# Attention output moved to the spare columns of the score PSUM tensor, with the attention tail of stages 1 and 2 rescheduled on PE, ACT and DVE

A Trainium2 kernel in raw Bass, reviewed for correctness before it was run.

## The reference

~~~python
import jax, jax.numpy as jnp
from jax import lax
import numpy as np
D_MODEL = 2048
BATCH = 1
SEQ = 256
DEPTH = 1
CHUNK = 64
EPS = 1e-6
RET_HEADS = 8
RET_QK_DIM = D_MODEL // 16
RET_V_DIM = D_MODEL // 8
RET_QK_WIDTH = RET_HEADS * RET_QK_DIM
RET_V_WIDTH = RET_HEADS * RET_V_DIM
ROPE_BASE = 10000.0
ATT_HEAD_DIM = 64
ATT_Q_HEADS = D_MODEL // ATT_HEAD_DIM
ATT_KV_HEADS = ATT_Q_HEADS // 8
ATT_Q_WIDTH = ATT_Q_HEADS * ATT_HEAD_DIM
ATT_KV_WIDTH = ATT_KV_HEADS * ATT_HEAD_DIM
ATT_WINDOW = 128
WIN_CHUNKS = ATT_WINDOW // CHUNK
SPLITS = (RET_QK_WIDTH, RET_QK_WIDTH, RET_V_WIDTH, RET_V_WIDTH, ATT_Q_WIDTH, ATT_KV_WIDTH, ATT_KV_WIDTH)
IN_WIDTH = sum(SPLITS)
N_BRANCHES = 2
D_FF = 4 * D_MODEL
kernel_name = "hybrid_retention_swa_sink_gated_block"
def rms_norm(x, g):
    xf = x.astype(jnp.float32)
    y = xf * lax.rsqrt(jnp.mean(xf * xf, axis=-1, keepdims=True) + EPS)
    return (y * g.astype(jnp.float32)).astype(x.dtype)
def rotary(t, pos):
    half = t.shape[-1] // 2
    inv = ROPE_BASE ** (-jnp.arange(half, dtype=jnp.float32) / half)
    ang = pos[:, None] * inv[None, :]
    cos = jnp.cos(ang)[None, :, None, :]
    sin = jnp.sin(ang)[None, :, None, :]
    tf = t.astype(jnp.float32)
    t1, t2 = tf[..., :half], tf[..., half:]
    return jnp.concatenate([t1 * cos - t2 * sin, t1 * sin + t2 * cos], axis=-1)
def retention_chunkwise(q, k, v):
    b, s, h, dk = q.shape
    dv = v.shape[-1]
    nc = s // CHUNK
    log_gamma = jnp.log1p(-jnp.exp2(-5.0 - jnp.arange(h, dtype=jnp.float32)))
    qc = q.astype(jnp.float32).reshape(b, nc, CHUNK, h, dk)
    kc = (k.astype(jnp.float32) * dk ** -0.5).reshape(b, nc, CHUNK, h, dk)
    vc = v.astype(jnp.float32).reshape(b, nc, CHUNK, h, dv)
    pos = jnp.arange(CHUNK, dtype=jnp.float32)
    intra_decay = jnp.exp(log_gamma[:, None, None] * jnp.abs(pos[:, None] - pos[None, :]))
    scores = jnp.einsum('bnihd,bnjhd->bnhij', qc, kc) * intra_decay
    intra = jnp.einsum('bnhij,bnjhe->bnihe', scores, vc)
    k_decay = jnp.exp(log_gamma[:, None] * (CHUNK - 1 - pos)[None, :])
    kv = jnp.einsum('bnjhd,hj,bnjhe->nbhde', kc, k_decay, vc)
    chunk_decay = jnp.exp(log_gamma * CHUNK)[:, None, None]
    def step(state, kv_n):
        return state * chunk_decay + kv_n, state
    init = jnp.zeros((b, h, dk, dv), jnp.float32)
    _, states = lax.scan(step, init, kv)
    q_decay = jnp.exp(log_gamma[:, None] * (pos + 1.0)[None, :])
    inter = jnp.einsum('bnihd,hi,nbhde->bnihe', qc, q_decay, states)
    return (intra + inter).reshape(b, s, h, dv)
def sliding_window_gqa_sinks(q, k, v, sinks):
    b, s, hq, dh = q.shape
    hkv = k.shape[2]
    g = hq // hkv
    nc = s // CHUNK
    prev = WIN_CHUNKS - 1
    qc = q.reshape(b, nc, CHUNK, hkv, g, dh)
    def windows(t):
        tp = jnp.pad(t.reshape(b, nc, CHUNK, hkv, dh), ((0, 0), (prev, 0), (0, 0), (0, 0), (0, 0)))
        return jnp.concatenate([tp[:, i:i + nc] for i in range(WIN_CHUNKS)], axis=2)
    kw, vw = windows(k), windows(v)
    logits = jnp.einsum('bnqhgd,bnkhd->bhgnqk', qc, kw).astype(jnp.float32) * (dh ** -0.5)
    key_chunk = jnp.arange(nc)[:, None] - prev + jnp.arange(WIN_CHUNKS * CHUNK)[None, :] // CHUNK
    valid = (key_chunk >= 0)[:, None, :]
    logits = jnp.where(valid, logits, -jnp.inf)
    sink = sinks.astype(jnp.float32).reshape(hkv, g)[None, :, :, None, None, None]
    m = jnp.maximum(jnp.max(logits, axis=-1, keepdims=True), sink)
    p = jnp.exp(logits - m)
    p = p / (jnp.sum(p, axis=-1, keepdims=True) + jnp.exp(sink - m))
    out = jnp.einsum('bhgnqk,bnkhd->bnqhgd', p.astype(v.dtype), vw)
    return out.reshape(b, s, hq * dh)
def setup_inputs(seed: int = 0) -> dict:
    key = jax.random.key(seed)
    ks = jax.random.split(key, 14)
    f32 = jnp.float32
    def w(k, shape, fan_in):
        return jax.random.normal(k, shape, f32) * (fan_in ** -0.5)
    def gain(k, shape):
        return 1.0 + 0.02 * jax.random.normal(k, shape, f32)
    return {
        "x": jax.random.normal(ks[0], (BATCH, SEQ, D_MODEL), f32),
        "norm_mix_g": gain(ks[1], (DEPTH, D_MODEL)),
        "w_in": w(ks[2], (DEPTH, D_MODEL, IN_WIDTH), D_MODEL),
        "ret_norm_g": gain(ks[3], (DEPTH, RET_V_WIDTH)),
        "attn_sinks": 0.5 * jax.random.normal(ks[4], (DEPTH, ATT_Q_HEADS), f32),
        "w_ret_branch": w(ks[5], (DEPTH, RET_V_WIDTH, D_MODEL), RET_V_WIDTH),
        "w_attn_branch": w(ks[6], (DEPTH, ATT_Q_WIDTH, D_MODEL), ATT_Q_WIDTH),
        "w_gate": w(ks[7], (DEPTH, D_MODEL, N_BRANCHES * D_MODEL), D_MODEL),
        "w_out": w(ks[8], (DEPTH, D_MODEL, D_MODEL), D_MODEL),
        "norm_ffn_g": gain(ks[9], (DEPTH, D_MODEL)),
        "w_up": w(ks[10], (DEPTH, D_MODEL, D_FF), D_MODEL),
        "w_down": w(ks[11], (DEPTH, D_FF, D_MODEL), D_FF),
        "norm_final_g": gain(ks[12], (D_MODEL,)),
    }
def reference(x, norm_mix_g, w_in, ret_norm_g, attn_sinks, w_ret_branch, w_attn_branch,
              w_gate, w_out, norm_ffn_g, w_up, w_down, norm_final_g):
    b, s, _ = x.shape
    pos = jnp.arange(s, dtype=jnp.float32)
    offsets = np.cumsum(SPLITS)[:-1].tolist()
    for l in range(DEPTH):
        h = rms_norm(x, norm_mix_g[l])
        proj = jnp.einsum('bsd,de->bse', h, w_in[l])
        rq, rk, rv, rg, aq, ak, av = jnp.split(proj, offsets, axis=-1)
        rq = rotary(rq.reshape(b, s, RET_HEADS, RET_QK_DIM), pos)
        rk = rotary(rk.reshape(b, s, RET_HEADS, RET_QK_DIM), pos)
        ret = retention_chunkwise(rq, rk, rv.reshape(b, s, RET_HEADS, RET_V_DIM))
        ret = ret * lax.rsqrt(jnp.mean(ret * ret, axis=-1, keepdims=True) + EPS)
        ret = ret.reshape(b, s, RET_V_WIDTH) * ret_norm_g[l].astype(jnp.float32)
        ret = (jax.nn.silu(rg.astype(jnp.float32)) * ret).astype(x.dtype)
        y_ret = jnp.einsum('bse,ed->bsd', ret, w_ret_branch[l])
        att = sliding_window_gqa_sinks(aq.reshape(b, s, ATT_Q_HEADS, ATT_HEAD_DIM),
                                       ak.reshape(b, s, ATT_KV_HEADS, ATT_HEAD_DIM),
                                       av.reshape(b, s, ATT_KV_HEADS, ATT_HEAD_DIM),
                                       attn_sinks[l])
        y_att = jnp.einsum('bse,ed->bsd', att, w_attn_branch[l])
        gates = jax.nn.sigmoid(jnp.einsum('bsd,de->bse', h, w_gate[l]).astype(jnp.float32))
        g_ret, g_att = jnp.split(gates, N_BRANCHES, axis=-1)
        merged = (g_ret * y_ret.astype(jnp.float32) + g_att * y_att.astype(jnp.float32)).astype(x.dtype)
        x = x + jnp.einsum('bsd,de->bse', merged, w_out[l])
        h2 = rms_norm(x, norm_ffn_g[l])
        u = jnp.square(jax.nn.relu(jnp.einsum('bsd,df->bsf', h2, w_up[l])))
        x = x + jnp.einsum('bsf,fd->bsd', u, w_down[l])
    return rms_norm(x, norm_final_g)
_drawn_inputs = setup_inputs
def setup_inputs(seed=0):
    import zlib
    import numpy as np
    out = dict(_drawn_inputs(seed))
    spreads = {}
    factors = {'norm_mix_g': 3.837,
     'ret_norm_g': 22.49,
     'attn_sinks': 195.07,
     'norm_ffn_g': 11.478,
     'norm_final_g': 24.535}
    for name, (base, spread) in spreads.items():
        noise = np.random.default_rng([zlib.crc32(name.encode()), seed]).standard_normal(out[name].shape)
        drawn = base * np.exp(spread * noise) if base else spread * noise
        out[name] = __import__('jax').numpy.asarray(drawn.astype(out[name].dtype))
    for name, factor in factors.items():
        out[name] = (out[name] * factor).astype(out[name].dtype)
    return out
~~~

## The kernel before

This version passed the check below.

Parts that the change does not touch are left out, as marked.

~~~python
import concourse.bass as bass
from concourse import mybir
from contextlib import ExitStack
import numpy as np
P = 128
D = 2048
S = 256
TILES = S // P
COLS = 512
KCH = D // P
UNITS = 8
UCH = KCH // UNITS
SQ = 32
LOADS = 4
GROUPS = D // COLS
GCH = COLS // P
EPS = 1e-6
CHUNK = 64
NCHUNK = S // CHUNK
RET_HEADS = 8
RET_QK = D // 16
RET_V = D // 8
ATT_D = 64
KV_HEADS = 4
RET_COLS = S + (S - P)
ATT_SCALE = ATT_D ** -0.5
OFF_RQK = 0
OFF_RV = 2 * RET_HEADS * RET_QK
OFF_RG = OFF_RV + D
OFF_AQ = OFF_RG + D
OFF_AKV = OFF_AQ + D
SMALL = P + 2 * TILES * (RET_QK // 2) + 4 * KCH
KEYS = [(0, CHUNK, 0), (0, 2 * CHUNK, 0), (CHUNK, 2 * CHUNK, 1), (2 * CHUNK, 2 * CHUNK, 2)]
class Block:
# ... lines 35 to 44 left out
    def unit(self, u):
        return self.number * UNITS + (u + 1)
    def part(self, u):
        return self.number * UNITS + (u - 1)
    def low(self, u):
        if self.ffn:
            return self.number * DVE_UNITS + (u + -1 + FFN * (UNITS - DVE_UNITS))
        return self.part(u)
def later(n):
    return not (type(n) is int and n == 0)
class Steps:
# ... lines 56 to 69 left out
LAST = 68
FFN = 37
DVE_UNITS = 6
ACT_COLS, DVE_COLS = 768, 640
WARM_UP = 10
OWN_STAGE1, OWN_STAGE2, OWN_STAGE3, OWN_STAGE4 = 17, 1, 1, 1
def build(nc, x, x_t, w_in, w_ret, w_att, w_gate, w_out, w_up, w_down, g_fin,
          small_c, decay_c, out):
    f32, f32r = mybir.dt.float32, mybir.dt.float32r
    ALU, ACT, AX = mybir.AluOpType, mybir.ActivationFunctionType, mybir.AxisListType
    ds = bass.ds
    ctx = ExitStack()
    with ctx:
        here = [(nc.sbuf_base + 63) // 64 * 64]
        def place(name, shape, dt, at=None):
            size = int(np.prod(shape[1:])) * 4
            if at is None:
# ... lines 87 to 89 left out
        def sem(name):
            return ctx.enter_context(nc.semaphore(name))
        K = 1024
# ... lines 93 to 140 left out
        qkT = place("qkT", [P, 2 * RET_HEADS, S], f32, at_c)
        qT = place("qT", [P, NCHUNK, 4, CHUNK], f32, at_c + 16 * K)
        keys = place("keys", [P, S], f32, at_c + 20 * K)
        decay = place("decay", [P, RET_HEADS, RET_COLS], f32, at_c + 16 * K)
# ... lines 145 to 149 left out
        prob = place("prob", [P, 4, P], f32, at_m + 10 * K)
        probT = place("probT", [P, 4, P], f32, at_m + 12 * K)
        acc = [ctx.enter_context(nc.psum_tensor(f"acc{i}", [P, TILES, COLS], f32)) for i in range(2)]
        tps = ctx.enter_context(nc.psum_tensor("tps", [P, GCH, S], f32))
        sps = ctx.enter_context(nc.psum_tensor("sps", [P, 4, P], f32))
        pps = ctx.enter_context(nc.psum_tensor("pps", [P, 4, P], f32))
        flat = "p a b -> p (a b)"
        rs_ps = [sps[:].rearrange(flat), pps[:].rearrange(flat)]
        score = tps[:].rearrange("p (h x) e -> p h (x e)", h=2)[:, :, 0:2 * P].rearrange("p h (m n) -> p h m n", n=P)
        out_ps = tps[:].rearrange("p (i t) e -> p i t e", t=TILES)
        raw_full = [sem(f"raw_full{s}") for s in range(LOADS)]
        hi_ready, lo_ready, unit_done = sem("hi_ready"), sem("lo_ready"), sem("unit_done")
        low_set, low_full = sem("low_set"), sem("low_full")
        evacuated = [sem("evacuated0"), sem("evacuated1")]
        xt_full = [sem(f"xt_full{u}") for u in range(UNITS)]
        first_full, second_full, third_full, x_full = sem("first_full"), sem("second_full"), sem("third_full"), sem("x_full")
        xt_gained, xt_hi = sem("xt_gained"), sem("xt_hi")
        half_hi, half_lo = sem("half_hi"), sem("half_lo")
        warm = sem("warm")
        gmix_full, const_full, fin_full = sem("gmix_full"), sem("const_full"), sem("fin_full")
        decay_full = sem("decay_full")
        xres_full = [sem(f"xres_full{j}") for j in range(GROUPS)]
        r_full, r_placed = sem("r_full"), sem("r_placed")
        turned_1 = sem("turned_1")
        group_keys = sem("group_keys")
# ... lines 175 to 180 left out
        pow_ready, rstd_ready = sem("pow_ready"), sem("rstd_ready")
        keys_ready, vshift, vst_ready, rope_ready = sem("keys_ready"), sem("vshift"), sem("vst_ready"), sem("rope_ready")
        s_full, negm_ready, exp_done, p_ready = sem("s_full"), sem("negm_ready"), sem("exp_done"), sem("p_ready")
        pt_full, pt_ready, av_full, att_hi, att_lo = sem("pt_full"), sem("pt_ready"), sem("av_full"), sem("att_hi"), sem("att_lo")
        kst_ready, rs_full, ptr_ready = sem("kst_ready"), sem("rs_full"), sem("ptr_ready")
        rssq_ready, rms_ready, rpow_ready, ret_ready = sem("rssq_ready"), sem("rms_ready"), sem("rpow_ready"), sem("ret_ready")
# ... lines 187 to 192 left out
        T_K, T_Q = 0, 1
# ... lines 194 to 198 left out
        spare = [a[:].rearrange("p (k n) s -> p k (n s)", n=COLS // S) for a in (ta_hi, ta_lo)]
        def last_slot(part, u):
            ring = (whi, wlo)[part]
            return ring[:, u * UCH:(u + 1) * UCH, :] if u < UNITS // 2 else spare[part][:, u * UCH - KCH // 2:(u + 1) * UCH - KCH // 2, :]
# ... lines 203 to 219 left out
        def _(sp):
# ... lines 221 to 254 left out
            for at in (slice(0, gmix_at.start), slice(gmix_at.stop, SMALL)):
                sp.dma_start(small[:, at], small_c[:, at]).then_inc(const_full, 16)
            sp.wait_ge(unit_done, 1)
            for s in range(2):
# ... lines 259 to 312 left out
        def _(pe):
            def gemm(B, hi, lo, u0, u1):
                for u in range(u0, u1):
                    if u == 0 and B.reused:
# ... lines 317 to 319 left out
                    if by_dma:
                        pe.wait_ge(low_full, B.before * 16 + 32)
                        pe.wait_ge(hi_ready, B.part(u))
                    elif not halves:
                        pe.wait_ge(lo_ready, B.low(u))
                    for kk in range(UCH):
# ... lines 326 to 329 left out
                        for t in range(TILES):
                            tok = slice(t * P, (t + 1) * P)
                            for n, (a, b) in enumerate(((hi, whi[:, slot, :]), (hi, low), (lo, whi[:, slot, :]))):
                                last = nc.tensor.matmul(paired(acc[B.parity][:, t, :]), a[:, k, tok], halves_in_turn(b),
                                                        start=(k == 0 and n == 0), stop=(k == KCH - 1 and n == 2))
                    last.then_inc(unit_done, 1)
            def scores(g, c):
                n = g * NCHUNK + c
                if c == 0:
                    pe.wait_ge(turned_1, g + (T_Q + 1))
                    pe.wait_ge(group_keys, g + 1)
                if later(n):
                    pe.wait_ge(exp_done, n)
                k0, kn, _ = KEYS[c]
                for m in range(2):
                    for h in range(2):
                        part = slice(h * 64, h * 64 + 64)
                        last = nc.tensor.matmul(score[:, h, m, 0:kn], qT[part, c, 2 * m:2 * m + 2, :].rearrange("p a n -> p (a n)"),
                                                keys[part, k0:k0 + kn], start=True, stop=True)
                last.then_inc(s_full, 1)
            def prob_transposes(g, c):
                n = g * NCHUNK + c
                pe.wait_ge(p_ready, n + 1)
                if later(n):
                    pe.wait_ge(att_lo, n)
                for pair in range(4):
                    last = nc.tensor.transpose(pps[:, pair, :], prob[:, pair, :], ident)
                last.then_inc(pt_full, 1)
            def rope_transposes(half):
                for m in range(2):
                    for t in range(TILES):
                        at = (half * 2 + m) * P
                        last = nc.tensor.transpose(sps[:, 2 * m + t, :], buf[1][:, t, at:at + P], ident)
                last.then_inc(r_full, 1)
            def attend(g, c):
                if c == 0:
                    pe.wait_ge(vst_ready, g + 1)
                pe.wait_ge(pt_ready, g * NCHUNK + c + 1)
                for h in range(2):
                    part = slice(h * 64, h * 64 + 64)
                    last = nc.tensor.matmul(pps[part, 2 * h:2 * h + 2, :].rearrange(flat), vst[:, KEYS[c][2], part],
                                            probT[:, 2 * h:2 * h + 2, :].rearrange(flat), start=True, stop=True)
                last.then_inc(av_full, 1)
            pe.wait_ge(warm, 1)
            for _ in range(WARM_UP):
                nc.tensor.matmul(pps[:, 0, :], mix[:, 0, 0:P], mix[:, 0, 0:P], start=True, stop=True)
            for k in range(UCH):
                pe.wait_ge((first_full, second_full)[k], 16)
                pe.wait_ge(xt_gained, k + 1)
                for t in range(TILES):
                    last = nc.tensor.matmul(paired(acc[0][:, t, :]), gained[:, k, t * P:(t + 1) * P], halves_in_turn(raw[:, k, :]),
                                            start=(k == 0), stop=False)
            last.then_inc(unit_done, 1)
            for u in range(1, UNITS):
                pe.wait_ge(hT_ready, u)
                gemm(Block(0), ta_hi, ta_lo, u, u + 1)
            pe.wait_ge(hT_ready, UNITS)
            def tail_a(g, B, hi, lo):
                gemm(B, hi, lo, 0, 1)
                attend(g, 0)
                gemm(B, hi, lo, 1, 4)
                prob_transposes(g, 1)
                scores(g, 2)
                gemm(B, hi, lo, 4, 5)
                attend(g, 1)
                pe.wait_ge(rope_ready, g + 1)
                rope_transposes(0)
                gemm(B, hi, lo, 5, 7)
                prob_transposes(g, 2)
                scores(g, 3)
                pe.wait_ge(r_placed, g * 2 + 1)
                rope_transposes(1)
                gemm(B, hi, lo, 7, 8)
                attend(g, 2)
            def stage1(j, first):
                A, R = Block(B1, 2, j), Block(B1 + 1, 2, j)
                if first:
                    gemm(A, ta_hi, ta_lo, 0, 8)
                    pe.wait_ge(const_full, 32)
                else:
                    tail_a(j - 1, A, ta_hi, ta_lo)
                gemm(R, ta_hi, ta_lo, 0, 3)
                if not first:
                    prob_transposes(j - 1, 3)
                gemm(R, ta_hi, ta_lo, 3, 4)
                if not first:
                    attend(j - 1, 3)
                gemm(R, ta_hi, ta_lo, 4, 5)
                scores(j, 0)
                gemm(R, ta_hi, ta_lo, 5, 8)
                prob_transposes(j, 0)
                scores(j, 1)
            stage1(0, True)
            with pe.Fori(1, 4) as j:
                stage1(j, False)
            tail_a(3, Block(B2), ta_hi, ta_lo)
            gemm(Block(B2 + 1), tb_hi, tb_lo, 0, 3)
            prob_transposes(3, 3)
            gemm(Block(B2 + 1), tb_hi, tb_lo, 3, 4)
            attend(3, 3)
            gemm(Block(B2 + 1), tb_hi, tb_lo, 4, 6)
            pe.wait_ge(att_lo, 16)
            gemm(Block(B2 + 1), tb_hi, tb_lo, 6, 8)
            with pe.Fori(1, 4) as j:
                gemm(Block(B2, 2, j), ta_hi, ta_lo, 0, 8)
                gemm(Block(B2 + 1, 2, j), tb_hi, tb_lo, 0, 8)
            def stage3(j, first):
                V, G = Block(B3, 2, j), Block(B3 + 1, 2, j)
                gemm(V, ta_hi, ta_lo, 0, 8)
                gemm(G, ta_hi, ta_lo, 0, 2)
                pe.wait_ge(kst_ready, j + 1)
                if not first:
                    pe.wait_ge(ptr_ready, j * 2)
                for i in range(2):
                    q = qkT[:, ds(j * 2 + i, 1), :].rearrange("p a n -> p (a n)")
                    nc.tensor.matmul(rs_ps[i][:, 0:S], kst[:, i, 0:P], q, start=True, stop=True)
                    nc.tensor.matmul(rs_ps[i][:, S:RET_COLS], kst[:, i, P:S],
                                     qkT[:, ds(j * 2 + i, 1), P:S].rearrange("p a n -> p (a n)"),
                                     start=True, stop=True).then_inc(rs_full, 1)
                gemm(G, ta_hi, ta_lo, 2, 5)
                pe.wait_ge(evacuated[1], V.turn + 1)
                pe.wait_ge(ptr_ready, j * 2 + 2)
                if not first:
                    pe.wait_ge(ret_read, j)
                for i in range(2):
                    v = [buf[0][:, t, i * RET_V:(i + 1) * RET_V] for t in range(TILES)]
                    nc.tensor.matmul(out_ps[:, i, 0, :], ptr[:, i, 0:P], v[0], start=True, stop=True)
                    nc.tensor.matmul(out_ps[:, i, 1, :], ptr[:, i, P:S], v[0], start=True, stop=False)
                    last = nc.tensor.matmul(out_ps[:, i, 1, :], ptr[:, i, S:RET_COLS], v[1], start=False, stop=True)
                last.then_inc(ret_full, 1)
# ... lines 460 to 482 left out
            def stage6(q, first, last=False):
                B = [Block(B6 + i, 8, q) for i in range(8)]
# ... lines 485 to 523 left out
        def _(act):
            def split(B, u0, u1):
                for u in range(u0, u1):
# ... lines 527 to 533 left out
                    nc.scalar.activation(whi[:, s:s + UCH, :], raw[:, u * UCH:(u + 1) * UCH, :],
                                         ACT.Copy).then_inc(hi_ready, 1)
            def negated(B):
                if B.ffn:
                    act.wait_ge(raw_full[LOADS - 1], B.number * 16 + 16)
                    act.wait_ge(unit_done, B.number * UNITS)
                    nc.scalar.activation(low4[:], raw[:, DVE_UNITS * UCH:KCH, :], ACT.Copy, scale=-1.0).then_inc(low_set, 1)
            def scaled(B, dst, func, scale):
                act.wait_ge(unit_done, B.unit(UNITS - 1))
# ... lines 543 to 545 left out
            def hi_from_turned(turn, dst, g):
                act.wait_ge(t_full, turn + 1)
                nc.scalar.activation(dst[:, ds(g * GCH, GCH), :], turned, ACT.Copy).then_inc(t_hi, 1)
            def hi_from_gained(turn, src, dst, g):
                act.wait_ge(t_free, turn + 1)
                nc.scalar.activation(dst[:, ds(g * GCH, GCH), :], src[:].rearrange("p t (k n) -> p (t k) n", n=S),
                                     ACT.Copy).then_inc(t_hi, 1)
            def exps(g, c):
                n = g * NCHUNK + c
                kn = KEYS[c][1]
                act.wait_ge(negm_ready, n + 1)
                if c:
# ... lines 558 to 561 left out
                nc.scalar.activation(es[:], esd[:], ACT.Exp).then_inc(exp_done, 1)
            def probs_out(g, c):
                n = g * NCHUNK + c
                act.wait_ge(pt_full, n + 1)
                if c:
                    act.wait_ge(av_full, n)
                nc.scalar.activation(probT[:], pps[:], ACT.Copy).then_inc(pt_ready, 1)
            def attended_hi(g, c):
                act.wait_ge(av_full, g * NCHUNK + c + 1)
                v = pps[:].rearrange("p (h m) (a q) -> p h (m a) q", h=2, a=2)
                for h in range(2):
                    part = slice(h * 64, h * 64 + 64)
                    last = nc.scalar.activation(tb_hi[part, ds(g * GCH, GCH), c * CHUNK:(c + 1) * CHUNK],
                                                v[part, h], ACT.Copy)
                last.then_inc(att_hi, 1)
            act.dma_start(small[:, gmix_at], small_c[:, gmix_at]).then_inc(gmix_full, 16)
            w = w_in[0:COLS, OFF_AKV:OFF_AKV + COLS].rearrange("(k p) n -> p k n", p=P)
            act.dma_start(raw[:, 0:1, :], w[:, 0:1, :]).then_inc(first_full, 16)
            act.wait_ge(warm, 1)
            nc.scalar.activation(negm[:], mix[:, 0, 0:4], ACT.Copy)
            B = Block(0)
            def hi_of_x(u):
                act.wait_ge(xt_full[u], 16)
                for k in range(u * UCH, (u + 1) * UCH):
                    last = nc.scalar.activation(ta_hi[:, k, :], xt[:, k, :], ACT.Copy, scale=gmix[:, k:k + 1])
                last.then_inc(xt_hi, 1)
            act.wait_ge(gmix_full, 16)
            hi_of_x(1)
            act.wait_ge(raw_full[0], 16)
            for k in range(UCH, 2 * UCH):
                nc.scalar.activation(whi[:, k, :], raw[:, k, :], ACT.Copy).then_inc(half_hi, 1)
            for u in range(2, UNITS):
                hi_of_x(u)
                split(B, u, u + 1)
            hi_of_x(0)
            def tail_a(g, B):
                split(B, 0, 1)
                exps(g, 0)
                split(B, 1, 4)
                probs_out(g, 0)
                split(B, 4, 5)
                exps(g, 1)
                attended_hi(g, 0)
                split(B, 5, 8)
                probs_out(g, 1)
            def tail_r(g, B):
                split(B, 0, 1)
                exps(g, 2)
                attended_hi(g, 1)
                split(B, 1, 3)
                probs_out(g, 2)
                split(B, 3, 4)
                exps(g, 3)
                attended_hi(g, 2)
            def stage1(j, first):
                A, R = Block(B1, 2, j), Block(B1 + 1, 2, j)
                if first:
                    split(A, 0, 4)
                    act.wait_ge(x_full, 16)
                    for t in range(TILES):
                        if t:
                            act.wait_ge(ssq_ready, t)
                        nc.scalar.activation(junk[:], xin[:, t, :], ACT.Square, accum_out=ssq[:, t:t + 1]).then_inc(ssq_ready, 1)
# ... lines 625 to 631 left out
                    for t, e in twice:
                        last = nc.scalar.activation(kd[:, t, :, e, :], kv[t][:, 0], ACT.Copy, scale=rstd[:, t:t + 1])
                    last.then_inc(keys_ready, 1)
                    for t, e in twice:
                        last = nc.scalar.activation(vd[:, 2 * t, :, e, :], kv[t][:, 1], ACT.Copy, scale=rstd[:, t:t + 1])
                    last.then_inc(evacuated[0], 1)
                    split(A, 6, 8)
                    split(R, 0, 4)
                else:
                    tail_a(j - 1, A)
                    tail_r(j - 1, R)
                    act.wait_ge(turned_1, j + T_Q)
                scaled(A, buf[0], ACT.Copy, rstd).then_inc(evacuated[1], 1)
                split(R, 4, 7)
                if not first:
                    probs_out(j - 1, 3)
                split(R, 7, 8)
                if not first:
                    attended_hi(j - 1, 3)
            stage1(0, True)
            with act.Fori(1, 4) as j:
                stage1(j, False)
            tail_a(3, Block(B2))
            tail_r(3, Block(B2 + 1))
            act.wait_ge(r_placed, 8)
            scaled(Block(B2), buf[2], ACT.Tanh, rstd_half).then_inc(evacuated[1], 1)
            split(Block(B2 + 1), 4, 7)
            probs_out(3, 3)
            split(Block(B2 + 1), 7, 8)
            attended_hi(3, 3)
            with act.Fori(1, 4) as j:
                G, A = Block(B2, 2, j), Block(B2 + 1, 2, j)
                split(G, 0, 8)
                split(A, 0, 4)
                act.wait_ge(evacuated[0], A.turn)
                scaled(G, buf[2], ACT.Tanh, rstd_half).then_inc(evacuated[1], 1)
                split(A, 4, 8)
# ... lines 669 to 682 left out
            def stage3(j, first):
                V, G = Block(B3, 2, j), Block(B3 + 1, 2, j)
                if first:
                    split(V, 0, 8)
                    act.wait_ge(r_placed, 8)
                else:
                    tail3(j - 1, V)
                    act.wait_ge(rs_full, j * 2)
                nc.scalar.activation(kst[:], qkT[:, ds(j * 2 + RET_HEADS, 2), :], ACT.Copy).then_inc(kst_ready, 1)
                split(G, 0, 2)
                if not first:
                    hi_from_gained(j + (T_STAGE3 - 1), buf[2], tb_hi, j - 1)
                split(G, 2, 4)
                if not first:
                    act.wait_ge(ret_full, j)
                scaled(V, buf[0], ACT.Copy, rstd).then_inc(evacuated[1], 1)
                split(G, 4, 8)
            stage3(0, True)
            with act.Fori(1, 4) as j:
                stage3(j, False)
            def stage4(j, first):
                G, R = Block(B4, 2, j), Block(B4 + 1, 2, j)
# ... lines 705 to 728 left out
            for j in range(GROUPS + 1):
                B = Block(B5 + j)
# ... lines 731 to 743 left out
            def stage6(q, first, last=False):
                B = [Block(B6 + i, 8, q) for i in range(8)]
# ... lines 746 to 772 left out
            def split_last(B):
                for u in range(UNITS):
                    if u % 2 == 0:
                        act.wait_ge(raw_full[u // 2], B.number * 16 + 16)
                    if u < UNITS // 2:
                        act.wait_ge(unit_done, B.unit(u - 4))
                    nc.scalar.activation(last_slot(0, u), raw[:, u * UCH:(u + 1) * UCH, :], ACT.Copy).then_inc(hi_ready, 1)
            def scaled_relu(B):
                scaled(B, buf[0], ACT.Relu, rstd2).then_inc(evacuated[B.parity], 1)
# ... lines 782 to 797 left out
        def _(dve):
            V_ = nc.vector
            mine = Steps(own)
            def split(B, u0, u1):
                for u in range(u0, min(u1, DVE_UNITS) if B.ffn else u1):
                    dve.wait_ge(hi_ready, B.part(u))
                    s = u * UCH % (KCH // 2)
                    V_.tensor_tensor(wlo[:, s:s + UCH, :], raw[:, u * UCH:(u + 1) * UCH, :],
                                     whi[:, s:s + UCH, :].bitcast(f32), ALU.subtract).then_inc(lo_ready, 1)
            pieces = [(i, o) for i in range(0, P, SQ) for o in range(0, P, SQ)]
            def turn(src, dst, n0, n1, done=None):
# ... lines 809 to 834 left out
            def gain(turn, dst, gains, g):
                dve.wait_ge(t_full, turn + 1)
                gsl = gains[:, ds(g * GCH, GCH)].unsqueeze(2).to_broadcast([P, GCH, S])
                V_.tensor_tensor(dst[:].rearrange("p t (k n) -> p (t k) n", n=S), turned, gsl, ALU.mult).then_inc(t_free, 1)
            def lo_from_gained(n, src, hi, lo, g, done):
                dve.wait_ge(t_hi, n)
                V_.tensor_tensor(lo[:, ds(g * GCH, GCH), :], src[:].rearrange("p t (k n) -> p (t k) n", n=S),
                                 hi[:, ds(g * GCH, GCH), :].bitcast(f32), ALU.subtract).then_inc(done, 1)
            def lo_from_turned(n, hi, lo, g):
                dve.wait_ge(t_hi, n)
                V_.tensor_tensor(lo[:, ds(g * GCH, GCH), :], turned, hi[:, ds(g * GCH, GCH), :].bitcast(f32),
                                 ALU.subtract).then_inc(t_free, 1)
            V_.memset(mix[:, 0, 0:P], 0.0).then_inc(warm, 1)
            dve.wait_ge(gmix_full, 16)
            B = Block(0)
# ... lines 850 to 859 left out
            for k in range(UCH, 2 * UCH):
                dve.wait_ge(half_hi, k - UCH + 1)
                V_.tensor_tensor(wlo[:, k, :], raw[:, k, :], whi[:, k, :].bitcast(f32), ALU.subtract).then_inc(half_lo, 1)
            for u in range(2, UNITS):
                lo_of_x(u, u)
# ... lines 865 to 867 left out
            for a in range(2):
                for h in range(2):
                    there = nsink[a * 64:(a + 1) * 64, :].rearrange("p (g h m) -> p g h m", h=2, m=2)[:, :, h, :]
                    here_ = sink[h * 64:(h + 1) * 64, :].rearrange("p (g m a) -> p g m a", m=2, a=2)[:, :, :, a]
                    mine.step(V_.tensor_scalar(there, here_, -1.0, None, ALU.mult))
            def maxima(g, c):
                n = g * NCHUNK + c
                dve.wait_ge(s_full, n + 1)
                if later(n):
                    dve.wait_ge(exp_done, n)
                mine.step(V_.tensor_reduce(mx[:].rearrange("p (h m) -> p h m", h=2), score[:, :, :, 0:KEYS[c][1]], AX.X, ALU.max))
                mine.wait(dve)
                mine.step(V_.scalar_tensor_tensor(negm[:], mx[:], -ATT_SCALE, nsink[:, ds(g * 4, 4)], ALU.mult, ALU.min))
                mine.wait(dve)
                V_.tensor_tensor(esd[:], negm[:], nsink[:, ds(g * 4, 4)], ALU.subtract).then_inc(negm_ready, 1)
            def normalise(g, c):
                n = g * NCHUNK + c
                kn = KEYS[c][1]
                dve.wait_ge(exp_done, n + 1)
                mine.step(V_.tensor_tensor(den[:], sums[:], es[:], ALU.add))
                mine.wait(dve)
                mine.step(V_.reciprocal(rden[:], den[:]))
                if c == 0:
                    mine.step(V_.memset(prob[:, :, kn:P], 0.0))
                mine.wait(dve)
                V_.tensor_tensor(prob[:, :, 0:kn], prob[:, :, 0:kn], rden[:].unsqueeze(2).to_broadcast([P, 4, kn]),
                                 ALU.mult).then_inc(p_ready, 1)
            def attended_lo(g, c):
                dve.wait_ge(att_hi, g * NCHUNK + c + 1)
                v = pps[:].rearrange("p (h m) (a q) -> p h (m a) q", h=2, a=2)
                for h in range(2):
                    part = slice(h * 64, h * 64 + 64)
                    at = (part, ds(g * GCH, GCH), slice(c * CHUNK, (c + 1) * CHUNK))
                    last = V_.tensor_tensor(tb_lo[at], v[part, h], tb_hi[at].bitcast(f32), ALU.subtract)
                last.then_inc(att_lo, 1)
            def rotate(g, B):
                dve.wait_ge(unit_done, B.unit(UNITS - 1))
                half = RET_QK // 2
                v = acc[B.parity][:].rearrange("p t (h x d b) -> p t x b h d", x=2, d=half, b=2)
                cos, sin = [[roper[:, a, t].unsqueeze(1).unsqueeze(2).to_broadcast([P, 2, 2, half]) for t in range(TILES)]
                            for a in range(2)]
                o = buf[1][:].rearrange("p t (h x d) -> p t h x d", x=2, d=half)
                tmp = [b[:].rearrange("p t (h d) -> p t h d", d=half)[:, :, 4 * i:4 * i + 4, :]
                       for b in (buf[2], buf[3]) for i in range(2)]
                for t in range(TILES):
                    part = [a[:, t].rearrange("p (b h) d -> p b h d", b=2) for a in tmp]
                    V_.tensor_tensor(part[0], v[:, t, 0], cos[t], ALU.mult)
                    V_.tensor_tensor(part[1], v[:, t, 1], sin[t], ALU.mult)
                    V_.tensor_tensor(part[2], v[:, t, 1], cos[t], ALU.mult)
                    last = V_.tensor_tensor(part[3], v[:, t, 0], sin[t], ALU.mult)
                last.then_inc(evacuated[B.parity], 1)
                dve.wait_ge(turned_1, g + T_Q)
                dve.wait_ge(evacuated[B.parity], B.turn + 1)
                V_.tensor_tensor(o[:, :, :, 0, :], tmp[0], tmp[1], ALU.subtract)
                V_.tensor_tensor(o[:, :, :, 1, :], tmp[2], tmp[3], ALU.add).then_inc(rope_ready, 1)
            def place_rope(g, half):
                dve.wait_ge(r_full, g * 2 + (half + 1))
                V_.tensor_copy(qkT[:, ds(g * 4 + 2 * half, 2), :], sps[:].rearrange("p (m t) n -> p m (t n)", t=TILES)).then_inc(r_placed, 1)
            def tail_a(g, B, R):
                split(B, 0, 1)
                normalise(g, 0)
                split(B, 1, 4)
                maxima(g, 1)
                rotate(g, R)
                split(B, 4, 6)
                normalise(g, 1)
                attended_lo(g, 0)
                split(B, 6, 8)
                maxima(g, 2)
                place_rope(g, 0)
            def tail_r(g, B):
                split(B, 0, 1)
                normalise(g, 2)
                attended_lo(g, 1)
                place_rope(g, 1)
                split(B, 1, 3)
                maxima(g, 3)
                split(B, 3, 4)
                normalise(g, 3)
                attended_lo(g, 2)
            def stage1(j, first):
                A, R = Block(B1, 2, j), Block(B1 + 1, 2, j)
                if first:
                    split(A, 0, 5)
                    dve.wait_ge(ssq_ready, 2)
                    V_.tensor_scalar(msq[:, 0:2], ssq[:], 1.0 / D, EPS, ALU.mult, ALU.add).then_inc(ms_ready, 1)
                    dve.wait_ge(pow_ready, 1)
                    V_.tensor_scalar(rstd_half[:], rstd[:], 0.5, None, ALU.mult).then_inc(rstd_ready, 1)
                    split(A, 5, 6)
# ... lines 957 to 968 left out
                    turn(by_chunk(buf[1][:]), to_tokens(kT[:]), 12, 16, turned_1)
                    split(R, 1, 4)
                else:
                    tail_a(j - 1, A, Block(B1 + 1, 2, j - 1))
                    tail_r(j - 1, R)
                dve.wait_ge(evacuated[1], A.turn + 1)
                turn(by_chunk(buf[0][:]), to_queries, 0, 5)
                split(R, 4, 5)
                turn(by_chunk(buf[0][:]), to_queries, 5, 16, turned_1)
                split(R, 5, 8)
                if not first:
                    attended_lo(j - 1, 3)
                maxima(j, 0)
            stage1(0, True)
            mine_at = OWN_STAGE1
            with dve.Fori(1, 4) as j:
                mine.enter_loop(j, 1, mine_at)
                stage1(j, False)
            mine.leave_loop(3, mine_at)
            def gate(B):
                dve.wait_ge(evacuated[1], B.turn + 1)
                mine.step(V_.tensor_scalar(buf[2][:], buf[2][:], 0.5, 0.5, ALU.mult, ALU.add))
            def gated_attention(j):
                B = Block(B2 + 1, 2, j)
                dve.wait_ge(unit_done, B.unit(UNITS - 1))
                mine.wait(dve)
                V_.tensor_tensor(by_half_tiles(mix[:, :, ds(j * COLS, COLS)]), by_half_tiles(buf[2][:]), unpaired_tiles(acc[0][:]),
                                 ALU.mult).then_inc(evacuated[0], 1)
            tail_a(3, Block(B2), Block(B2 - 1))
            tail_r(3, Block(B2 + 1))
            split(Block(B2 + 1), 4, 5)
            gate(Block(B2))
            split(Block(B2 + 1), 5, 8)
            attended_lo(3, 3)
            with dve.Fori(1, 4) as j:
                mine.enter_loop(j, 1, OWN_STAGE2)
                split(Block(B2, 2, j), 0, 4)
                gated_attention(j - 1)
                split(Block(B2, 2, j), 4, 8)
                split(Block(B2 + 1, 2, j), 0, 5)
                gate(Block(B2, 2, j))
                split(Block(B2 + 1, 2, j), 5, 8)
            mine.leave_loop(3, OWN_STAGE2)
            def tail3(j, B):
# ... lines 1013 to 1026 left out
                dve.wait_ge(evacuated[0], Block(B3 + 1, 2, j).turn + 1)
                V_.scalar_tensor_tensor(buf[3][:].rearrange(flat), buf[2][:].rearrange(flat), 1.0,
                                        buf[3][:].rearrange(flat), ALU.add, ALU.mult).then_inc(gated_ready, 1)
                split(B, 4, 5)
                dve.wait_ge(gated_ready, j + 1)
# ... lines 1032 to 1045 left out
            def stage3(j, first):
                V, G = Block(B3, 2, j), Block(B3 + 1, 2, j)
# ... lines 1048 to 1064 left out
            def merge(j):
                B = Block(B4 + 1, 2, j)
# ... lines 1067 to 1073 left out
            def stage4(j, first):
                G, R = Block(B4, 2, j), Block(B4 + 1, 2, j)
# ... lines 1076 to 1101 left out
            for j in range(GROUPS + 1):
                B = Block(B5 + j)
# ... lines 1104 to 1127 left out
            def stage6(q, first, last=False):
                B = [Block(B6 + i, 8, q) for i in range(8)]
# ... lines 1130 to 1148 left out
            def split_last(B):
                for u in range(UNITS):
                    dve.wait_ge(hi_ready, B.part(u))
                    V_.tensor_tensor(last_slot(1, u), raw[:, u * UCH:(u + 1) * UCH, :],
                                     last_slot(0, u).bitcast(f32), ALU.subtract).then_inc(lo_ready, 1)
            stage6(0, True)
            with dve.Fori(1, 3) as q:
# ... lines 1156 to 1180 left out
        def _(pool):
# ... lines 1182 to 1190 left out
            for g in range(KV_HEADS):
                if g:
                    pool.wait_ge(s_full, g * NCHUNK)
                nc.gpsimd.tensor_copy(keys[:], kT[:, g, :]).then_inc(group_keys, 1)
                if g:
                    pool.wait_ge(av_full, g * NCHUNK)
                nc.gpsimd.tensor_copy(vst[:], vwin[:, :, g, :]).then_inc(vst_ready, 1)
            for j in range(4):
                pool.wait_ge(rms_ready, j + 1)
# ... lines 1200 to 1220 left out
def kernel(x, norm_mix_g, w_in, ret_norm_g, attn_sinks, w_ret_branch, w_attn_branch, w_gate, w_out,
# ... lines 1222 to 1239 left out
    for name, a in given.items():
        arrays["in_" + name] = np.ascontiguousarray(a)
        args[name] = nc.dram_tensor("in_" + name, a.shape, mybir.dt.float32, kind="ExternalInput").ap()
    out = nc.dram_tensor("out_0", (S, D), mybir.dt.float32, kind="ExternalOutput").ap()
# ... lines 1244 to 1247 left out
~~~

## The change

The attended values used to share the `pps` bank with the transposed probabilities, so each chunk's transposes had to wait until the previous chunk's output had been split into high and low parts. The change puts the attended values into the columns of `tps` that `score` leaves unused. `prob_transposes` then only needs the previous `pt_ready`, and `attend` takes over the `att_lo` wait. The small attention steps are then regrouped between longer gemm runs, and the high and low evacuations and the rope placement move later so that PE stalls less.

~~~diff
--- before.py
+++ after.py
@@ -155,8 +155,9 @@
         pps = ctx.enter_context(nc.psum_tensor("pps", [P, 4, P], f32))
         flat = "p a b -> p (a b)"
         rs_ps = [sps[:].rearrange(flat), pps[:].rearrange(flat)]
         score = tps[:].rearrange("p (h x) e -> p h (x e)", h=2)[:, :, 0:2 * P].rearrange("p h (m n) -> p h m n", n=P)
+        attended = [tps[h * 64:(h + 1) * 64, 2 * h + 1, :] for h in range(2)]
         out_ps = tps[:].rearrange("p (i t) e -> p i t e", t=TILES)
         raw_full = [sem(f"raw_full{s}") for s in range(LOADS)]
         hi_ready, lo_ready, unit_done = sem("hi_ready"), sem("lo_ready"), sem("unit_done")
         low_set, low_full = sem("low_set"), sem("low_full")
@@ -350,9 +351,9 @@
             def prob_transposes(g, c):
                 n = g * NCHUNK + c
                 pe.wait_ge(p_ready, n + 1)
                 if later(n):
-                    pe.wait_ge(att_lo, n)
+                    pe.wait_ge(pt_ready, n)
                 for pair in range(4):
                     last = nc.tensor.transpose(pps[:, pair, :], prob[:, pair, :], ident)
                 last.then_inc(pt_full, 1)
             def rope_transposes(half):
@@ -363,12 +364,15 @@
                 last.then_inc(r_full, 1)
             def attend(g, c):
                 if c == 0:
                     pe.wait_ge(vst_ready, g + 1)
-                pe.wait_ge(pt_ready, g * NCHUNK + c + 1)
+                n = g * NCHUNK + c
+                pe.wait_ge(pt_ready, n + 1)
+                if later(n):
+                    pe.wait_ge(att_lo, n)
                 for h in range(2):
                     part = slice(h * 64, h * 64 + 64)
-                    last = nc.tensor.matmul(pps[part, 2 * h:2 * h + 2, :].rearrange(flat), vst[:, KEYS[c][2], part],
+                    last = nc.tensor.matmul(attended[h], vst[:, KEYS[c][2], part],
                                             probT[:, 2 * h:2 * h + 2, :].rearrange(flat), start=True, stop=True)
                 last.then_inc(av_full, 1)
             pe.wait_ge(warm, 1)
             for _ in range(WARM_UP):
@@ -384,24 +388,24 @@
                 pe.wait_ge(hT_ready, u)
                 gemm(Block(0), ta_hi, ta_lo, u, u + 1)
             pe.wait_ge(hT_ready, UNITS)
             def tail_a(g, B, hi, lo):
-                gemm(B, hi, lo, 0, 1)
+                gemm(B, hi, lo, 0, 4)
                 attend(g, 0)
-                gemm(B, hi, lo, 1, 4)
                 prob_transposes(g, 1)
                 scores(g, 2)
-                gemm(B, hi, lo, 4, 5)
-                attend(g, 1)
+                gemm(B, hi, lo, 4, 7)
                 pe.wait_ge(rope_ready, g + 1)
                 rope_transposes(0)
-                gemm(B, hi, lo, 5, 7)
+                attend(g, 1)
                 prob_transposes(g, 2)
                 scores(g, 3)
+                gemm(B, hi, lo, 7, 8)
+            def tail_r(g):
                 pe.wait_ge(r_placed, g * 2 + 1)
                 rope_transposes(1)
-                gemm(B, hi, lo, 7, 8)
                 attend(g, 2)
+                prob_transposes(g, 3)
             def stage1(j, first):
                 A, R = Block(B1, 2, j), Block(B1 + 1, 2, j)
                 if first:
                     gemm(A, ta_hi, ta_lo, 0, 8)
@@ -409,13 +413,12 @@
                 else:
                     tail_a(j - 1, A, ta_hi, ta_lo)
                 gemm(R, ta_hi, ta_lo, 0, 3)
                 if not first:
-                    prob_transposes(j - 1, 3)
-                gemm(R, ta_hi, ta_lo, 3, 4)
+                    tail_r(j - 1)
+                gemm(R, ta_hi, ta_lo, 3, 5)
                 if not first:
                     attend(j - 1, 3)
-                gemm(R, ta_hi, ta_lo, 4, 5)
                 scores(j, 0)
                 gemm(R, ta_hi, ta_lo, 5, 8)
                 prob_transposes(j, 0)
                 scores(j, 1)
@@ -423,9 +426,9 @@
             with pe.Fori(1, 4) as j:
                 stage1(j, False)
             tail_a(3, Block(B2), ta_hi, ta_lo)
             gemm(Block(B2 + 1), tb_hi, tb_lo, 0, 3)
-            prob_transposes(3, 3)
+            tail_r(3)
             gemm(Block(B2 + 1), tb_hi, tb_lo, 3, 4)
             attend(3, 3)
             gemm(Block(B2 + 1), tb_hi, tb_lo, 4, 6)
             pe.wait_ge(att_lo, 16)
@@ -567,13 +570,12 @@
                     act.wait_ge(av_full, n)
                 nc.scalar.activation(probT[:], pps[:], ACT.Copy).then_inc(pt_ready, 1)
             def attended_hi(g, c):
                 act.wait_ge(av_full, g * NCHUNK + c + 1)
-                v = pps[:].rearrange("p (h m) (a q) -> p h (m a) q", h=2, a=2)
                 for h in range(2):
                     part = slice(h * 64, h * 64 + 64)
                     last = nc.scalar.activation(tb_hi[part, ds(g * GCH, GCH), c * CHUNK:(c + 1) * CHUNK],
-                                                v[part, h], ACT.Copy)
+                                                attended[h].rearrange("p (k q) -> p k q", q=CHUNK), ACT.Copy)
                 last.then_inc(att_hi, 1)
             act.dma_start(small[:, gmix_at], small_c[:, gmix_at]).then_inc(gmix_full, 16)
             w = w_in[0:COLS, OFF_AKV:OFF_AKV + COLS].rearrange("(k p) n -> p k n", p=P)
             act.dma_start(raw[:, 0:1, :], w[:, 0:1, :]).then_inc(first_full, 16)
@@ -600,20 +602,19 @@
                 split(B, 1, 4)
                 probs_out(g, 0)
                 split(B, 4, 5)
                 exps(g, 1)
+                split(B, 5, 8)
                 attended_hi(g, 0)
-                split(B, 5, 8)
                 probs_out(g, 1)
             def tail_r(g, B):
                 split(B, 0, 1)
                 exps(g, 2)
+                split(B, 1, 3)
                 attended_hi(g, 1)
-                split(B, 1, 3)
                 probs_out(g, 2)
                 split(B, 3, 4)
                 exps(g, 3)
-                attended_hi(g, 2)
             def stage1(j, first):
                 A, R = Block(B1, 2, j), Block(B1 + 1, 2, j)
                 if first:
                     split(A, 0, 4)
@@ -643,8 +644,9 @@
                     act.wait_ge(turned_1, j + T_Q)
                 scaled(A, buf[0], ACT.Copy, rstd).then_inc(evacuated[1], 1)
                 split(R, 4, 7)
                 if not first:
+                    attended_hi(j - 1, 2)
                     probs_out(j - 1, 3)
                 split(R, 7, 8)
                 if not first:
                     attended_hi(j - 1, 3)
@@ -652,11 +654,12 @@
             with act.Fori(1, 4) as j:
                 stage1(j, False)
             tail_a(3, Block(B2))
             tail_r(3, Block(B2 + 1))
-            act.wait_ge(r_placed, 8)
+            act.wait_ge(rope_ready, 4)
             scaled(Block(B2), buf[2], ACT.Tanh, rstd_half).then_inc(evacuated[1], 1)
             split(Block(B2 + 1), 4, 7)
+            attended_hi(3, 2)
             probs_out(3, 3)
             split(Block(B2 + 1), 7, 8)
             attended_hi(3, 3)
             with act.Fori(1, 4) as j:
@@ -893,13 +896,13 @@
                 V_.tensor_tensor(prob[:, :, 0:kn], prob[:, :, 0:kn], rden[:].unsqueeze(2).to_broadcast([P, 4, kn]),
                                  ALU.mult).then_inc(p_ready, 1)
             def attended_lo(g, c):
                 dve.wait_ge(att_hi, g * NCHUNK + c + 1)
-                v = pps[:].rearrange("p (h m) (a q) -> p h (m a) q", h=2, a=2)
                 for h in range(2):
                     part = slice(h * 64, h * 64 + 64)
                     at = (part, ds(g * GCH, GCH), slice(c * CHUNK, (c + 1) * CHUNK))
-                    last = V_.tensor_tensor(tb_lo[at], v[part, h], tb_hi[at].bitcast(f32), ALU.subtract)
+                    last = V_.tensor_tensor(tb_lo[at], attended[h].rearrange("p (k q) -> p k q", q=CHUNK),
+                                            tb_hi[at].bitcast(f32), ALU.subtract)
                 last.then_inc(att_lo, 1)
             def rotate(g, B):
                 dve.wait_ge(unit_done, B.unit(UNITS - 1))
                 half = RET_QK // 2
@@ -930,22 +933,20 @@
                 maxima(g, 1)
                 rotate(g, R)
                 split(B, 4, 6)
                 normalise(g, 1)
-                attended_lo(g, 0)
                 split(B, 6, 8)
                 maxima(g, 2)
-                place_rope(g, 0)
+                attended_lo(g, 0)
             def tail_r(g, B):
                 split(B, 0, 1)
                 normalise(g, 2)
-                attended_lo(g, 1)
-                place_rope(g, 1)
                 split(B, 1, 3)
                 maxima(g, 3)
+                place_rope(g, 0)
+                attended_lo(g, 1)
                 split(B, 3, 4)
                 normalise(g, 3)
-                attended_lo(g, 2)
             def stage1(j, first):
                 A, R = Block(B1, 2, j), Block(B1 + 1, 2, j)
                 if first:
                     split(A, 0, 5)
@@ -974,12 +975,16 @@
                 dve.wait_ge(evacuated[1], A.turn + 1)
                 turn(by_chunk(buf[0][:]), to_queries, 0, 5)
                 split(R, 4, 5)
                 turn(by_chunk(buf[0][:]), to_queries, 5, 16, turned_1)
-                split(R, 5, 8)
+                split(R, 5, 7)
+                if not first:
+                    place_rope(j - 1, 1)
+                    attended_lo(j - 1, 2)
+                split(R, 7, 8)
+                maxima(j, 0)
                 if not first:
                     attended_lo(j - 1, 3)
-                maxima(j, 0)
             stage1(0, True)
             mine_at = OWN_STAGE1
             with dve.Fori(1, 4) as j:
                 mine.enter_loop(j, 1, mine_at)
@@ -997,9 +1002,12 @@
             tail_a(3, Block(B2), Block(B2 - 1))
             tail_r(3, Block(B2 + 1))
             split(Block(B2 + 1), 4, 5)
             gate(Block(B2))
-            split(Block(B2 + 1), 5, 8)
+            split(Block(B2 + 1), 5, 7)
+            place_rope(3, 1)
+            attended_lo(3, 2)
+            split(Block(B2 + 1), 7, 8)
             attended_lo(3, 3)
             with dve.Fori(1, 4) as j:
                 mine.enter_loop(j, 1, OWN_STAGE2)
                 split(Block(B2, 2, j), 0, 4)
~~~

## The check

The check is the build for the chip, then a run in the instruction-level simulator with its race detector on. The run must end, and the outputs must be finite and agree with the reference within bounds. The ways it can end:

A. it passes
B. a data race: two accesses to the same memory (SBUF, PSUM or DRAM) that nothing orders, a PSUM bank conflict among them
C. a semaphore race: a wait that different increments can meet, or an increment or clear that is not ordered with a wait and can change what the wait sees
D. deadlock or hang: instructions wait on each other for ever, whether the build finds the cycle, the simulator stops, or the run times out
E. NaN or inf turns up in an output or on the way
F. wrong values: finite, but they differ from the reference by more than the check allows
G. a read of memory that was never written or still holds another tile's data, or an access out of bounds
H. the build refuses the kernel: no space, an operand or instruction that the hardware rules do not allow, or a check of the builder such as low-precision accumulation
I. the chip stops the program with an error

## The review, before the run

**Layout.** `tps` is `[P, 4, 256]` f32, which is two 2 KiB banks. `score` takes columns 0–255 of bank h on all 128 partitions. `attended[h] = tps[h*64:(h+1)*64, 2*h+1, :]` takes columns 256–511 of the same bank h, on partitions 0–63 for h=0 and 64–127 for h=1. The bytes are disjoint, but every attended value now shares bank and quadrants with a score block.

**Bank ordering (least trusted).** The Trainium skill's PSUM page says two engines may not touch one bank and quadrant at once, even at different columns, and that reads against reads count. Every score/attended pair on different engines therefore needs an order. The waits here are aimed at attended against attended (`att_lo`) and score against score (`exp_done`, `s_full`, `negm_ready`).

- `attend(g,3)` against `scores(j,0)`: PE now issues these back to back. `attended_hi(j-1,3)` on ACT waits only for `av_full`, so it starts reading banks 0 and 1 when `attend` completes. `scores(j,0)` waits for `turned_1`, `group_keys` and `exp_done >= 4j`, all of which can be met by then, and writes the same banks. ACT has usually finished `split(R,7,8)`, which needs only unit R3, while PE runs R4. Overlap is nearly certain.
- `scores(g,2)` against `attended_hi(g,0)`: `scores` needs `exp_done >= 4g+2`, and the ACT read needs `av_full >= 4g+1`. Neither implies the other. The same holds for `scores(g,3)` against `attended_hi(g,1)`.
- `attend(g,0)` against `maxima(g,1)` and `exps(g,1)`: PE waits for `pt_ready >= 4g+1` and the low parts of A0–A3. All of these precede the two readers in DVE and ACT order, so the write is unordered with both reads.
- `attended_lo(g,0)` against `exps(g,2)`: both follow `maxima(g,2)` with nothing between them. Likewise `maxima(j,0)` on DVE against `attended_hi(j-1,3)` on ACT.
- Ordered: `attended_lo(g,0)` after `scores(g,2)`, and `attended_lo(g,1)` after `scores(g,3)`, because the maxima wait for `s_full` first.

In the version before, `tps` held only scores here, and the `pps` accesses were serialised by `att_lo`.

**Data hazards by byte.** These are safe.
- `attend(n)` waits for `att_lo >= n`, so chunk n-1 has been read by both engines.
- `prob_transposes(n)` waits for `pt_ready >= n`, which is the copy out of `pps`.
- `probT` is guarded by `av_full`, and for c=0 by PE order through `pt_full`.

**Written bits.** `scores` with `start=True` clears the bits of the shared bank, but not its data. `attend` is a single `start=True, stop=True` matmul, so nothing accumulates across the clear.

**Rope.** `rope_transposes(1)` waits for `r_placed >= 2g+1`. `rope_transposes(0)` of the next group follows `rope_ready`, which DVE raises after `place_rope(g,1)`. `rotate` rewrites `buf[1]` only after DVE has waited for both `r_full` counts.

**`buf[2]`.** `act.wait_ge(rope_ready, 4)` covers the last reads of the `rotate` temporaries. Keeping `r_placed, 8` would have deadlocked against `gate`. Stage 3 still waits for `r_placed, 8` before it reads `qkT`.

**Deadlock.** One iteration was traced with the four-unit `whi` ring.
- `attend(g,3)` needs `att_lo(g,2)`, which needs R5 and R6 split. Those need only R1 and R2 done, and PE finished both before `tail_r`.
- R7's split needs R3, which precedes `attend(g,3)`.
- The stage 2 epilogue closes the same way: `att_lo` 16 follows the split of unit 7, which needs unit 3.

**Counts.** There are still 4 `av_full`, `att_hi`, `att_lo`, `pt_full` and `pt_ready` per group. DVE own steps stay 8+9=17. `attend(0,0)` in the loop waits for `att_lo >= 0`, which is trivially met.

**Shapes.** The 64×256 output viewed as `(k q)` equals the old `(m a) q` order, so values are unchanged.

The byte-level protocol holds and no cycle appears. What is missing is an order between some of the score traffic and attended traffic in one bank.

A 0.20, B 0.68, C 0.02, D 0.04, E 0.01, F 0.02, G 0.01, H 0.01, I 0.01

Forecast: B

## The result

The version failed with a data race.

~~~text
PsumBankConflict: PSUM bank conflict (core 0): PE WRITE(tps) and the earlier DVE READ(tps) both use PSUM bank 4, partitions 0-31, and nothing orders them: the earlier instruction is DVE instruction #96 and engine PE is only synchronized with DVE instructions through #95. Two engines may not access one 2048-byte PSUM bank within the same 32-partition quadrant at the same time, reads included and whether or not their bytes overlap (here partitions 0-127 on DVE and 0-63 on PE): the bank is one single-ported RAM per partition and the hardware does not arbitrate. On trn2 the NEFF runs to completion and NRT reports TRAINIUM_NC_ERROR_TYPE_PSUM_COLLISION (NRT_EXEC_COMPLETED_WITH_ERR, code 1004), a colliding read can return corrupted data and a colliding Activation or DVE write is mostly dropped; measured for every pairing of a PE write, an Activation read or write and a DVE read or write in one block, clean across quadrants and across banks. Order the two with a semaphore wait, or put them on different banks. (neuron-cc's scheduler fences such pairs, in a pass concourse does not run; Tile serializes the accesses to each PSUM bank.)
Prior Instruction I-8481 : DVE TensorReduce wait:S[exp_done]>=R[DVE_tmp_8452] out=[dt.float32@mx_81_set:[[4, 128], [1, 4]]] in=[dt.float32@tps_set:[[1024, 128], [512, 2], [128, 2], [1, 128]]] op=AluOpType.max axis=AxisListType.X  update:S[own]++1
Current Instruction I-1422 :  PE Matmult wait:S[att_lo]>=R[PE_tmp_1416] out=[dt.float32@tps_set+256:[[1024, 64], [1, 256]]] in=[dt.float32@probT_101_set:[[512, 128], [1, 256]], dt.float32@vst_65_set:[[384, 128], [1, 64]]] start_tensor_calc=True stop_tensor_calc=True tile_size=(128, 64) tile_position=(0, 0) 
~~~

## Why

**The lines.** The change places the attended output in the score tensor: `attended = [tps[h * 64:(h + 1) * 64, 2 * h + 1, :] for h in range(2)]`. `acc` fills PSUM banks 0–3, so `tps` is banks 4 and 5. In each bank `score` holds columns 0–255 and `attended[h]` holds columns 256–511. The bytes are disjoint, but the bank and the quadrants are shared. Before the change `attend` wrote `pps`.

**Which pair the message names.**
- The PE matmul writes `tps_set+256` on 64 partitions at tile position (0, 0), so it is the h=0 half, in bank 4.
- Its weights are `vst_65_set` with no offset, so `KEYS[c][2]` is 0 and c is 0 or 1.
- It waits on `att_lo` through a register, which fits the loop.
- The DVE instruction is a `TensorReduce` over 128 keys, so it is `maxima(g, c)` with c of 1, 2 or 3.
- `attend(g, 1)` is ordered after `maxima(g, 2)`. It waits for `att_lo` 4g+1, and `attended_lo(g, 0)` now follows `maxima(g, 2)` on DVE.
- `maxima(g, 2)` and `maxima(g, 3)` wait for scores that PE issues after `attend(g, 0)`, so that leaves `attend(g, 0)` against `maxima(g, 1)`.

**Why nothing orders them.** On PE, `tail_a` runs `gemm(B, hi, lo, 0, 4)` and then `attend(g, 0)`. The gemm's `pe.wait_ge(lo_ready, B.low(u))` reaches the DVE split of unit 3 of A. On DVE the order is `split(B, 1, 4)` and then `maxima(g, 1)`. The reduce is therefore the first DVE compute instruction after the last one PE has waited for. This agrees with "only synchronized with DVE instructions through #95" and the reader being #96.

The other waits do not help. `pt_ready` 4g+1 leads back to `normalise(g, 0)`, which is earlier on DVE. `att_lo` 4g leads back to the previous group, and on the first trip it is a wait for 0.

**Other pairs.** The same sharing leaves more pairs open in the code, for example `scores(j, 0)` on PE against `attended_hi(j - 1, 3)` on ACT. The run reported one pair, so these were not seen to fail.

**Repair.** No repair is shown. The one with evidence behind it is to take the change back whole, because the version before passed.

Moving only the output back to `pps`, with `prob_transposes` waiting for `att_lo` again, should deadlock under the new schedule (not run). On PE, `prob_transposes(g, 1)` stands before `scores(g, 2)` and would wait for `att_lo` 4g+1. On DVE, `maxima(g, 2)` stands before `attended_lo(g, 0)` and waits for `s_full` from `scores(g, 2)`.

A narrow fix for the reported pair is `pe.wait_ge(exp_done, n + 2)` in `attend` for c == 0 (not run). It places `attend(g, 0)` after `exps(g, 1)`, and so after `maxima(g, 1)`. It leaves other pairs open, such as `scores(j, 0)` against `attended_hi(j - 1, 3)`. `acc`, `tps`, `sps` and `pps` together take all eight banks, so there is no spare bank to move the output to.

**Unrelated.** The `rope_ready, 4` wait on ACT and the later `place_rope` calls play no part in this message.

**Not settled.** The evidence does not fix whether the two instructions overlapped in time, or how many further pairs a run would report. The lines of `exps` that would show its score reads are left out.

## On a chip

Yes, if the two overlap in time: the Trainium skill's PSUM page reports that a PE write and a VectorE read in one bank and quadrant, even at disjoint columns, raise `PSUM_COLLISION` with status 1004, and that the colliding read mostly returns wrong data. Here that read would be the score maximum. Whether the two would overlap on a given run is not shown.

## The review in hindsight

The review was right in both letter and cause. The deciding step was the layout paragraph, which saw that disjoint bytes still meant "every attended value now shares bank and quadrants with a score block", and the bank-ordering section then asked of several cross-engine pairs which wait orders them.

Its third bullet is the reported pair: "`attend(g,0)` against `maxima(g,1)` and `exps(g,1)`". Its reason, that PE's waits reach no further than `pt_ready` and the low parts of A0–A3 and that these precede the readers, is the #95 and #96 of the message.

It gave most weight to another pair, `scores(j,0)` against `attended_hi(j-1,3)`, as the likely overlap. That pair is also unordered in the code, but it comes later in the trip than the one reported. The bullets naming `exps` take its read of `score` as given, and the lines that would show it are left out.

## What to carry to other kernels

When a change moves a PSUM result into the unused columns of another tensor, list every access of both tenants by bank and 32-partition quadrant, and find an ordering wait for each pair on different engines, reads against reads included. Waits that protect the bytes of each tenant need not order one tenant against the other. For each pair, find the last instruction of the other engine that the waits reach and look at what comes after it. A schedule rebuilt around a new placement may also not survive undoing the placement alone, so trace the waits again for a partial revert.
